# A change to a kernel

A Trainium2 kernel in Tile. Each change is traced through the code before it is run; then its result is given, and at the end why.

## The inputs

From the reference program:

~~~python
D_MODEL = 1024
BATCH = 1
SEQ = 1024
DEPTH = 1
N_META = 16
GDN_HEADS = D_MODEL // 256
GDN_DK = 128
GDN_DV = 128
FOX_HEADS = D_MODEL // 128
FOX_DH = 64
D_MIX = GDN_HEADS * GDN_DV + FOX_HEADS * FOX_DH
CONV_K = 4
CHUNK = 64
BLOCK_Q = 128
D_FF = -(-8 * D_MODEL // (3 * 256)) * 256
EPS = 1e-6
MASK_VALUE = -1e30
GDN_QKV = 2 * GDN_HEADS * GDN_DK + GDN_HEADS * GDN_DV
IN_SIZES = (GDN_HEADS * GDN_DK, GDN_HEADS * GDN_DK, GDN_HEADS * GDN_DV, GDN_HEADS * GDN_DV,
            GDN_HEADS, GDN_HEADS,
            FOX_HEADS * FOX_DH, FOX_HEADS * FOX_DH, FOX_HEADS * FOX_DH, FOX_HEADS)
D_IN = sum(IN_SIZES)
IN_SPLITS = tuple(int(s) for s in np.cumsum(IN_SIZES)[:-1])
kernel_name = "hymba_gdn_fox_hybrid_layer"
_drawn_inputs = setup_inputs
def setup_inputs(seed: int = 0) -> dict:
    key = jax.random.key(seed)
    ks = jax.random.split(key, 15)
    nrm = jax.random.normal
    dt = jnp.exp(jax.random.uniform(ks[6], (DEPTH, GDN_HEADS), minval=math.log(1e-3), maxval=math.log(1e-1)))
    return {
        "x": nrm(ks[0], (BATCH, SEQ, D_MODEL), jnp.float32),
        "meta_tokens": nrm(ks[1], (N_META, D_MODEL), jnp.float32),
        "attn_norm_w": 1.0 + 0.02 * nrm(ks[2], (DEPTH, D_MODEL), jnp.float32),
        "w_in": nrm(ks[3], (DEPTH, D_MODEL, D_IN), jnp.float32) * D_MODEL ** -0.5,
        "conv_w": nrm(ks[4], (DEPTH, CONV_K, GDN_QKV), jnp.float32) * CONV_K ** -0.5,
        "a_log": jnp.log(jax.random.uniform(ks[5], (DEPTH, GDN_HEADS), minval=1.0, maxval=16.0)),
        "dt_bias": dt + jnp.log(-jnp.expm1(-dt)),
        "gdn_norm_w": 1.0 + 0.02 * nrm(ks[7], (DEPTH, GDN_DV), jnp.float32),
        "fgate_b": 2.0 + 0.5 * nrm(ks[8], (DEPTH, FOX_HEADS), jnp.float32),
        "w_out": nrm(ks[9], (DEPTH, D_MIX, D_MODEL), jnp.float32) * D_MIX ** -0.5,
        "ffn_norm_w": 1.0 + 0.02 * nrm(ks[10], (DEPTH, D_MODEL), jnp.float32),
        "w_gate": nrm(ks[11], (DEPTH, D_MODEL, D_FF), jnp.float32) * D_MODEL ** -0.5,
        "w_up": nrm(ks[12], (DEPTH, D_MODEL, D_FF), jnp.float32) * D_MODEL ** -0.5,
        "w_down": nrm(ks[13], (DEPTH, D_FF, D_MODEL), jnp.float32) * D_FF ** -0.5,
        "final_norm_w": 1.0 + 0.02 * nrm(ks[14], (D_MODEL,), jnp.float32),
    }
def setup_inputs(seed=0):
    import zlib
    import numpy as np
    out = dict(_drawn_inputs(seed))
    spreads = {}
    factors = {'attn_norm_w': 3.374, 'gdn_norm_w': 6.799, 'ffn_norm_w': 11.542, 'final_norm_w': 8.258}
    for name, (base, spread) in spreads.items():
        noise = np.random.default_rng([zlib.crc32(name.encode()), seed]).standard_normal(out[name].shape)
        drawn = base * np.exp(spread * noise) if base else spread * noise
        out[name] = __import__('jax').numpy.asarray(drawn.astype(out[name].dtype))
    for name, factor in factors.items():
        out[name] = (out[name] * factor).astype(out[name].dtype)
    return out
~~~

## The kernel

This version passes the check below. Parts that the changes do not touch are left out, as marked.

~~~python
import math
from contextlib import ExitStack
import concourse.bass as bass
import concourse.tile as tile
from concourse import mybir
from concourse._compat import with_exitstack
from concourse.masks import make_identity
F32 = mybir.dt.float32
F32R = mybir.dt.float32r
AF = mybir.ActivationFunctionType
ALU = mybir.AluOpType
AX = mybir.AxisListType
P = 128
D = 1024
KT = D // P
NM = 16
S = 1024
T = NM + S
NT = S // P
GH = 4
FH = 8
DH = 64
DFF = 2816
NFF = DFF // P
EPS = 1e-6
WMAX = 1056
GQ, GK, GV, GZ, FQ, FK, FV = 0, 512, 1024, 1536, 2056, 2568, 3080
# ... lines 28 to 33 stand in the diff
                     dbg=None, stop=99):
    nc = tc.nc
    x, out, w_in, conv_w = x[0], out[0], w_in[0], conv_w[0]
    w_out, w_gate, w_up, w_down = w_out[0], w_gate[0], w_up[0], w_down[0]
    w_in_v = w_in.rearrange("(k p) n -> p k n", p=P)
    def dump(name, ap):
        if dbg and name in dbg:
            nc.sync.dma_start(dbg[name], ap)
    const = ctx.enter_context(tc.tile_pool(name="const", bufs=1))
    dram = ctx.enter_context(tc.tile_pool(name="dram", bufs=1, space=bass.MemoryType.DRAM))
# ... lines 44 to 46 left out
    def ps_mm(name):
        return bank("mm", MMB, name)
    def ps_s(name):
        return bank("sp", 2, name)
    def ps_t(name):
        return bank("tp", 5 - MMB, name)
    def ps_v(name):
        return bank("pv", 1, name)
    ident = const.tile([P, P], F32, name="ident")
    make_identity(nc, ident)
    ones = const.tile([P, P], F32, name="ones")
    nc.gpsimd.memset(ones, 1.0)
    triu = const.tile([P, P], F32, name="triu")
    nc.gpsimd.memset(triu, 1.0)
    nc.gpsimd.affine_select(triu, triu, pattern=[[1, P]], compare_op=ALU.is_ge, fill=0.0,
                            base=0, channel_multiplier=-1)
    mhalf = const.tile([P, 32], F32, name="mhalf")
    nc.gpsimd.memset(mhalf, -0.5)
# ... lines 65 to 73 stand in the diff
    k_d = dram.tile([4, P, 2, T], F32, name="k_d")
    v_d = dram.tile([FH, T, P], F32, name="v_d")
    c_d = dram.tile([FH, T], F32, name="c_d")
    o_d = dram.tile([12, P, S], F32, name="o_d")
    ri_d = dram.tile([FH, S], F32, name="ri_d")
    wraw = ctx.enter_context(tc.tile_pool(name="wraw", bufs=2))
    wsp = ctx.enter_context(tc.tile_pool(name="wsp", bufs=4))
    def split(dst_hi, dst_lo, src):
        nc.scalar.copy(dst_hi, src)
        nc.vector.tensor_sub(dst_lo, src, dst_hi.bitcast(F32))
    def load_w(parts, name):
        n = sum(m for _, m in parts)
        raw = wraw.tile([P, WMAX], F32, tag="raw", name=f"raw_{name}")
# ... lines 87 to 93 left out
        hi = wsp.tile([P, WMAX], F32R, tag="whi", name=f"whi_{name}")
        lo = wsp.tile([P, WMAX], F32R, tag="wlo", name=f"wlo_{name}")
        split(hi[:, :n], lo[:, :n], raw[:, :n])
        return hi, lo
    def win_block(c0, n, name):
        ws = ([], [])
        for i in range(2):
            k0 = KT // 2 * i
            hl = load_w([(w_in_v[:, k0:k0 + KT // 2, c0:c0 + n], KT // 2 * n)], f"{name}_{i}")
            for o, t in zip(ws, hl):
                o.extend(t[:, n * k:n * k + n] for k in range(KT // 2))
        return ws
    def mm3(dst, pairs):
        n = len(pairs)
        for i, (lh, ll, rh, rl) in enumerate(pairs):
# ... lines 109 to 114 stand in the diff
    def bcast(ap, shape):
        return ap.to_broadcast(shape) if hasattr(ap, "to_broadcast") else ap.broadcast_to(shape)
    uctx = ExitStack()
    upool = uctx.enter_context(tc.tile_pool(name="upool", bufs=1, side="right"))
    uh = upool.tile([P, KT, T], F32R, name="uh")
    ul = upool.tile([P, KT, T], F32R, name="ul")
    gpool = ctx.enter_context(tc.tile_pool(name="gpool", bufs=1))
    pre = ExitStack()
# ... lines 123 to 126 left out
    def norm_to(src, rows, wb, hi, lo, col, pool, nm):
# ... lines 128 to 134 left out
        for g in range(2):
            pt = ps_t(f"pt_{nm}_{g}")
# ... lines 137 to 142 left out
    def tok_cols(t):
        return (0, NM) if t < 0 else (NM + P * t, P)
    def proj_tm(t, w, c0, n, name, tag=ps_mm):
        col, rows = tok_cols(t)
        acc = tag(name)
        mm3(acc[:rows, :n], [(uh[:, k, col:col + rows], ul[:, k, col:col + rows],
                              w[0][k][:, c0:c0 + n], w[1][k][:, c0:c0 + n]) for k in range(KT)])
        return acc
    def proj_fm(w, m0, c0, n, name):
        acc = ps_mm(name)
        mm3(acc[:, :n], [(w[0][k][:, m0:m0 + P], w[1][k][:, m0:m0 + P],
                          uh[:, k, c0:c0 + n], ul[:, k, c0:c0 + n]) for k in range(KT)])
        return acc
    gt = gpool.tile([P, NT + 1, 8], F32, name="gt")
    fr = gpool.tile([P, NT + 1, FH], F32, name="fr")
    nc.gpsimd.memset(gt[:, NT], 0.0)
    nc.gpsimd.memset(fr[:, NT], 0.0)
    zp = pre.enter_context(tc.tile_pool(name="zp", bufs=3))
    def load_norm(t):
        rows = NM if t < 0 else P
# ... lines 163 to 167 left out
    for t in range(NT):
# ... lines 169 to 171 left out
        acc = proj_tm(t, w, 0, 264, f"z1_{t}")
        nc.vector.tensor_copy(gt[:, t], acc[:, 256:264])
        zt = zp.tile([P, 256], F32, tag="zt", name=f"zt1_{t}")
        nc.scalar.activation(zt, acc[:, :256], AF.Silu)
        nc.sync.dma_start(rec_d[t, :, 7, 2:4], zt.rearrange("p (h c) -> p h c", h=2))
    load_norm(-1)
    dump("uh", uh.bitcast(F32))
    dump("ul", ul.bitcast(F32))
    acc = proj_tm(-1, w, 256, 8, "zg")
    nc.vector.tensor_copy(gt[:NM, NT], acc[:NM, :8])
    pre.close()
    def softplus(y, n, nm):
        sh = [P, NT + 1, n]
        a = gpool.tile(sh, F32, name=f"spa_{nm}")
        b = gpool.tile(sh, F32, name=f"spb_{nm}")
        u = gpool.tile(sh, F32, name=f"spu_{nm}")
        l = gpool.tile(sh, F32, name=f"spl_{nm}")
        V = nc.vector
        V.scalar_tensor_tensor(a, y, -1.0, y, op0=ALU.mult, op1=ALU.min)
        nc.scalar.activation(a, a, AF.Exp)
        V.tensor_scalar(u, a, 1.0, None, op0=ALU.add)
        nc.scalar.activation(l, u, AF.Ln)
        V.scalar_tensor_tensor(b, u, -1.0, a, op0=ALU.add, op1=ALU.subtract)
        V.reciprocal(u, u)
        V.tensor_mul(b, b, u)
        V.tensor_sub(l, l, b)
        V.tensor_scalar(a, y, 0.0, None, op0=ALU.max)
        V.tensor_add(l, l, a)
        return l
    NS = NT + 1
    gsm = gpool.tile([P, 16], F32, name="gsm")
# ... lines 203 to 210 left out
    beta = gpool.tile([P, NS, GH], F32, name="beta")
    nbeta = gpool.tile([P, NS, GH], F32, name="nbeta")
    nc.scalar.activation(beta, gt[:, :, 0:4], AF.Exp, scale=-1.0)
    nc.vector.tensor_scalar(beta, beta, 1.0, None, op0=ALU.add)
# ... lines 215 to 233 left out
    egl = gpool.tile([P, NS, GH], F32, name="egl")
    negc_ = gpool.tile([P, NS, GH], F32, name="negegc")
    nc.scalar.activation(egc, gcs, AF.Exp)
    nc.vector.tensor_scalar(negc_, egc, -1.0, None, op0=ALU.mult)
    nc.vector.tensor_sub(kdec, gla, gcs)
    nc.scalar.activation(kdec, kdec, AF.Exp)
    nc.scalar.activation(egl, gla, AF.Exp)
    gch = gpool.tile([P, GH, NT], F32, name="gch")
    nc.vector.tensor_copy(gch, gcs[:, 0:NT].rearrange("p t h -> p h t"))
    pg2 = ps_t("pg2")
    nc.tensor.transpose(pg2[:32, :P], gch.rearrange("p h t -> p (h t)"), ident)
    gct = gpool.tile([32, P], F32, name="gct")
    nc.vector.tensor_copy(gct, pg2[:32, :P])
    nc.sync.dma_start(gc_d.rearrange("h (t c) -> (h t) c", c=P), gct)
    nc.tensor.transpose(pg2[:GH, P:P + NM], gcs[:NM, NT, :], ident[:NM, :NM])
    gcmt = gpool.tile([GH, NM], F32, name="gcmt")
    nc.vector.tensor_copy(gcmt, pg2[:GH, P:P + NM])
    gcm_d = dram.tile([GH, NM], F32, name="gcm_d")
    nc.sync.dma_start(gcm_d, gcmt)
    gcmr = gpool.tile([NM, GH, NM], F32, name="gcmr")
    nc.sync.dma_start(gcmr, gcm_d.partition_broadcast(NM))
    dump("beta", beta)
    dump("gcs", gcs)
# ... lines 257 to 260 left out
    fp = uctx.enter_context(tc.tile_pool(name="fp", bufs=2, side="right"))
    gpc = ExitStack()
    gp = gpc.enter_context(tc.tile_pool(name="gp", bufs=1))
# ... lines 264 to 271 left out
    rq = gpool.tile([P, GH, NT], F32, name="rq")
    rk = gpool.tile([P, GH, NS], F32, name="rk")
    recv = rec_d.rearrange("t p o h c -> p o h t c")
    def conv_silu(w, m0, m, dst, nm):
        xt = gp.tile([P, 3 + T], F32, tag="cx", bufs=2, name=f"cx_{nm}")
        nc.gpsimd.memset(xt[:, 0:3], 0.0)
        for c0, n in TCH:
            acc = proj_fm(w, m0, c0, n, f"pj_{nm}_{c0}")
# ... lines 280 to 286 left out
    def tr8(src, nm):
        pts = []
        for g in range(2):
            pt = ps_t(f"tr_{nm}_{g}")
# ... lines 291 to 297 left out
    def gdn_pre(h, kq, vt):
# ... lines 299 to 302 left out
        for g, pt in enumerate(tr8(kq[:, 0], f"k{h}")):
# ... lines 304 to 306 left out
        pt = ps_t(f"trm_{h}")
        nc.tensor.transpose(pt[:NM, 0:P], kq[:, 0, 0:NM], ident)
        nc.tensor.transpose(pt[:NM, P:2 * P], vt[:, 0:NM], ident)
        mkv = gp.tile([NM, 2, P], F32, tag="mkv", name=f"mkv_{h}")
# ... lines 311 to 314 left out
        for g, pt in enumerate(tr8(kq[:, 1], f"q{h}")):
# ... lines 316 to 328 left out
        rkr = gp.tile([P, T], F32, tag="rkr", name=f"rkr_{h}")
        nc.sync.dma_start(rkr, rk_d[h].partition_broadcast(P))
        nc.vector.tensor_mul(kq[:, 0], kq[:, 0], rkr)
        gcr = gp.tile([P, NT, P], F32, tag="gcr", name=f"gcr_{h}")
# ... lines 333 to 338 left out
        na = gp.tile([P, NT, P], F32, tag="na", name=f"na_{h}")
        nc.gpsimd.affine_select(na, e, pattern=[[0, NT], [-1, P]], compare_op=ALU.is_gt, fill=0.0,
                                base=0, channel_multiplier=1)
        nc.gpsimd.affine_select(e, e, pattern=[[0, NT], [1, P]], compare_op=ALU.is_ge, fill=0.0,
                                base=0, channel_multiplier=-1)
        for g in range(4):
# ... lines 345 to 350 left out
            for i in range(2):
                t = 2 * g + i
                nc.vector.scalar_tensor_tensor(na[:, t], pqv[:, i, 0], nbeta[:, t, h:h + 1], na[:, t],
                                               op0=ALU.mult, op1=ALU.mult)
            nc.vector.tensor_mul(e[:, 2 * g:2 * g + 2], pqv[:, :, 1], e[:, 2 * g:2 * g + 2])
        kf = gp.tile([P, NT], F32, tag="kf", name=f"kf_{h}")
        nc.vector.tensor_mul(kf, rk[:, h, 0:NT], kdec[:, 0:NT, h])
        nc.gpsimd.tensor_tensor(ktok, ktok, kf[:, :, None].broadcast_to([P, NT, P]), op=ALU.mult)
        vtok = gp.tile([P, NT, P], F32, tag="sq", name=f"vtok_{h}")
        for g, pt in enumerate(tr8(vt, f"v{h}")):
            nc.scalar.copy(vtok[:, 4 * g:4 * g + 4], v3(pt, 4))
# ... lines 362 to 368 stand in the diff
        nc.sync.dma_start(recv[:, 2, h], vtok)
        nc.sync.dma_start(recv[:, 1, h], v3(kq[:, 0, NM:T]))
        nc.sync.dma_start(recv[:, 5, h], gcr)
        pm = ps_t(f"pm_{h}")
        nc.tensor.matmul(pm[:NM, :NM], kq[:, 0, 0:NM], kq[:, 0, 0:NM], start=True, stop=True)
        em = gp.tile([NM, NM], F32, tag="em", name=f"em_{h}")
        nc.vector.tensor_scalar(em, gcmr[:, h], gcs[:NM, NT, h:h + 1], None, op0=ALU.subtract)
        nc.vector.scalar_tensor_tensor(em, em, -1.0, em, op0=ALU.mult, op1=ALU.min)
        nc.scalar.activation(em, em, AF.Exp)
        nc.gpsimd.affine_select(em, em, pattern=[[-1, NM]], compare_op=ALU.is_gt, fill=0.0,
                                base=0, channel_multiplier=1)
        nc.vector.scalar_tensor_tensor(nam[:, h], pm[:NM, :NM], nbeta[:NM, NT, h:h + 1], em,
                                       op0=ALU.mult, op1=ALU.mult)
# ... lines 382 to 387 stand in the diff
        vts = [gp.tile([P, T], F32, tag="vt", bufs=2, name=f"vt_{2 * hp + i}") for i in range(2)]
        w = win_block(GK + c, 256, f"gk{hp}")
        for i in range(2):
            conv_silu(w, P * i, 4 + 2 * hp + i, kqs[i][:, 0], f"k{hp}{i}")
        w = win_block(GQ + c, 256, f"gq{hp}")
        for i in range(2):
            conv_silu(w, P * i, 2 * hp + i, kqs[i][:, 1], f"q{hp}{i}")
        w = win_block(GV + c, 256, f"gv{hp}")
        for i in range(2):
# ... lines 397 to 403 stand in the diff
    gpc.close()
    if stop <= 2:
        uctx.close()
# ... lines 407 to 586 stand in the diff
        nc.sync.dma_start(ra, rec_d[t, :, 1:3])
        rb = sp.tile([P, 2, GH, P], F32, tag="rb", bufs=2, name=f"rb_{t}")
        nc.sync.dma_start(rb, rec_d[t, :, 3:5])
        rc = sp.tile([P, 2, GH, P], F32, tag="rc", bufs=2, name=f"rc_{t}")
        nc.sync.dma_start(rc, rec_d[t, :, 5:7])
        zt = sp.tile([P, GH, P], F32, tag="zt", bufs=2, name=f"zt_{t}")
        nc.sync.dma_start(zt, rec_d[t, :, 7])
# ... lines 594 to 627 stand in the diff
        nc.scalar.activation(sq, oc, AF.Square)
        os = sp.tile([P, 4, GH], F32, tag="os", bufs=2, name=f"os_{t}")
        V.tensor_reduce(os[:, 0], sq, AX.X, ALU.add)
        rqs = os[:, 3]
        V.tensor_scalar(rqs, rq[:, :, t], P ** -0.5, None, op0=ALU.mult)
        V.tensor_mul(os[:, 1], os[:, 0], rqs)
        V.tensor_mul(os[:, 1], os[:, 1], rqs)
        inv_rms(os[:, 2], os[:, 1], GH, 1.0 / P, os[:, 0])
        V.tensor_mul(os[:, 2], os[:, 2], rqs)
# ... lines 637 to 648 stand in the diff
    def att_head(h):
        m, hb = h // 2, h % 2
        rows = slice(DH * hb, DH * hb + DH)
        kk = ak.tile([P, 2, T], F32R, tag="kk", bufs=2, name=f"kk_{h}")
        sa = ak.tile([P, S], F32R, tag="sa", bufs=2, name=f"sa_{h}")
        for i in range(2):
            half = slice(DH * i, DH * i + DH)
            nc.sync.dma_start(sa[half].bitcast(F32), q_d[m, i, rows])
            nc.sync.dma_start(kk[half].bitcast(F32), k_d[m, rows])
        cr = ap_.tile([P, T], F32, tag="cr", bufs=2, name=f"cr_{h}")
        nc.sync.dma_start(cr, c_d[h].partition_broadcast(P))
        vt = ap_.tile([P, NT, P], F32R, tag="vt", bufs=2, name=f"avt_{h}")
        nc.sync.dma_start(vt.bitcast(F32), v_d[h, NM:T].rearrange("(t p) d -> p t d", p=P))
        vmt = ak.tile([NM, P], F32R, tag="vmt", bufs=2, name=f"avm_{h}")
        nc.sync.dma_start(vmt.bitcast(F32), v_d[h, 0:NM])
        for g in range(NT // GRP):
            att_group(g, h, m, rows, kk, sa, cr, vt, vmt)
    def att_group(g, h, m, rows, kk, sa, cr, vt, vmt):
        nk = GRP * (g + 1)
        nm = f"{g}_{h}"
        pts = []
        for j in range(GRP * g, nk):
            n = NM + P * (j + 1)
            pr = ap_.tile([P, NM + P * nk], F32, tag=f"pr{g}", bufs=5, name=f"pr_{nm}_{j}")
# ... lines 673 to 694 left out
        po = ps_v(f"po_{nm}")
        for kt in range(-1, nk):
            c0, rows_k = (0, NM) if kt < 0 else (NM + P * kt, P)
            j0 = max(0, kt - GRP * g)
            pt = ps_t(f"pt_{nm}_{kt}")
# ... lines 700 to 710 left out
        for i in range(2):
            nc.sync.dma_start(o_d[GH + 4 * i + m, rows, 512 * g:512 * g + 512], oa[DH * i:DH * i + DH])
    def att_sums(h):
        rr = ap_.tile([P, NT], F32, tag="rr", bufs=2, name=f"rr_{h}")
        V.reciprocal(rr, rsum[:, h])
        pt = ps_t(f"prr_{h}")
        nc.tensor.transpose(pt[:NT, :P], rr, ident)
# ... lines 718 to 730 stand in the diff
        nc.scalar.activation(dst, src, AF.Square, accum_out=sst[:, 0:1])
        inv_rms(sst[:, 2:3], sst[:, 0:1], 1, 1.0 / D, sst[:, 1:2])
# ... lines 733 to 742 stand in the diff
    ogl = wo.tile([P, 4, S], F32R, name="ogl")
    for tt in range(NT):
        of = wo.tile([P, 4, P], F32, tag="of", bufs=2, name=f"ofg_{tt}")
        cols = slice(P * tt, P * tt + P)
        nc.sync.dma_start(of, o_d[0:4, :, cols].rearrange("k p c -> p k c"))
        split(ogh[:, :, cols], ogl[:, :, cols], of)
    wvs = {}
    def wout_gdn(nb, tt):
# ... lines 751 to 758 left out
        cols, nbc = slice(P * tt, P * tt + P), slice(512 * nb, 512 * nb + 512)
        ht = wo.tile([P, 512], F32, tag="ht", bufs=3, name=f"ht_{tt}_{nb}")
        nc.sync.dma_start(ht, x[cols, nbc])
        acc = ps_mm(f"wog_{tt}_{nb}")
        mm3(acc, [(ogh[:, k, cols], ogl[:, k, cols], wv[0][k], wv[1][k]) for k in range(4)])
# ... lines 764 to 770 stand in the diff
            wout_gdn(*fills.pop(0))
    dump("og", o_d[0:GH])
    dump("of", o_d[GH:])
    wo0c.close()
    atc.close()
    akc.close()
    hp_ = ctx.enter_context(tc.tile_pool(name="hp", bufs=1))
    u2h = hp_.tile([P, KT, S], F32R, name="u2h")
    u2l = hp_.tile([P, KT, S], F32R, name="u2l")
    with tc.tile_pool(name="wo1", bufs=1, side="right") as wo:
# ... lines 781 to 785 left out
            of = wo.tile([P, 8, P], F32, tag="of", bufs=2, name=f"of_{tt}")
# ... lines 787 to 799 left out
        for nb in range(2):
            hi, lo = (wo.tile([P, 4, 512], F32R, name=f"wof{q}{nb}") for q in "hl")
            for i in range(2):
                raw = wraw.tile([P, WMAX], F32, tag="raw", name=f"raw_wof{nb}{i}")[:, :1024]
# ... lines 804 to 808 left out
        for tt in range(NT):
# ... lines 810 to 814 left out
            for nb in range(2):
                wv = wfs[nb]
                acc = ps_mm(f"wof_{tt}_{nb}")
# ... lines 818 to 823 left out
            for g in range(2):
                pt = ps_t(f"u2t_{tt}_{g}")
# ... lines 826 to 842 left out
    for f0 in range(0, NFF, GF):
# ... lines 844 to 867 left out
        for tt in range(NT):
            tc_ = slice(P * tt, P * tt + P)
            for nb in range(2):
                cols = slice(512 * nb, 512 * nb + 512)
                acc = ps_t(f"d_{f0}_{tt}_{nb}")
# ... lines 873 to 892 left out
    for i, (shape, dtype) in enumerate(_OUTS):
# ... lines 894 to 899 left out
~~~

## The check

Each version is built for the chip and then run in the instruction-level simulator with its race detector on. The run must end, and the outputs must be finite and agree with the reference within bounds. A version can fail by a data race, a semaphore race, a deadlock, NaN or inf, wrong values, a read of memory that it has not written, or a refusal by the build. The simulator fills memory that was never written with NaN and refuses most reads of bytes that still belong to an earlier tile. Tile gives a tile its slot at its first write; tiles of one tag take their slots in the order in which the code first writes them, while other ready work may be reordered; a deadlock over slots is found when the kernel is built.

## Change 1, to the kernel above

~~~diff
--- before.py
+++ after.py
@@ -28,6 +28,41 @@
 TCH = ((0, 348), (348, 346), (694, 346))
 GRP = 4
 MMB = 2
+LV0 = 85.0
+class PeOrder:
+    def __init__(self):
+        self.t = 0.0
+        self.eng = {"act": 0.0, "dve": 0.0, "pool": 0.0}
+        self.chains = []
+        self.fill = None
+    def pe(self, us):
+        self.t += us
+        return self.t
+    def on(self, eng, us, ready=None):
+        self.eng[eng] = max(self.eng[eng], self.t) + us
+        return max(self.eng[eng], (self.t if ready is None else ready) + us) + 0.12
+    def add(self, gen, ready=0.0, front=False):
+        self.chains.insert(0 if front else len(self.chains), [gen, ready])
+    def step_fill(self):
+        if self.fill is not None and next(self.fill, "end") == "end":
+            self.fill = None
+        return self.fill is not None
+    def run(self, until):
+        while not until():
+            due = [c for c in self.chains if c[1] <= self.t]
+            if not due and self.step_fill():
+                continue
+            if not due:
+                if not self.chains:
+                    return
+                due = [min(self.chains, key=lambda c: c[1])]
+                self.t = max(self.t, due[0][1])
+            c = due[0]
+            r = next(c[0], None)
+            if r is None:
+                self.chains.remove(c)
+            else:
+                c[1] = r
 @with_exitstack
 def tile_hymba_layer(ctx, tc, x, meta, attn_norm_w, w_in, conv_w, a_log, dt_bias, gdn_norm_w,
                      fgate_b, w_out, ffn_norm_w, w_gate, w_up, w_down, final_norm_w, out,
@@ -65,9 +100,8 @@
     gc_d = dram.tile([GH, S], F32, name="gc_d")
     rk_d = dram.tile([GH, T], F32, name="rk_d")
     rec_d = dram.tile([NT, P, 8, GH, P], F32, name="rec_d")
-    ad_d = dram.tile([4, GH, NT, 32, 32], F32, name="ad_d")
-    td_d = dram.tile([4, GH, NT, 32, 32], F32, name="td_d")
-    ud_d = dram.tile([4, GH, NT, 32, 32], F32, name="ud_d")
+    ad_d = dram.tile([2, 4, 2, NT, 32, 32], F32, name="ad_d")
+    ud_d = dram.tile([2, 4, 2, NT, 32, 32], F32, name="ud_d")
     am_d = dram.tile([GH, NM, NM], F32, name="am_d")
     um_d = dram.tile([GH, NM, NM], F32, name="um_d")
     q_d = dram.tile([4, 2, P, S], F32, name="q_d")
@@ -109,6 +143,14 @@
             nc.tensor.matmul(dst, lh, rh, start=(i == 0), stop=False)
             nc.tensor.matmul(dst, lh, rl, start=False, stop=False)
             nc.tensor.matmul(dst, ll, rh, start=False, stop=(i == n - 1))
+    od = PeOrder()
+    def mm3g(dst, pairs, us):
+        n = len(pairs)
+        for i, (lh, ll, rh, rl) in enumerate(pairs):
+            for a, b, first, last in ((lh, rh, i == 0, False), (lh, rl, False, False), (ll, rh, False, i == n - 1)):
+                nc.tensor.matmul(dst, a, b, start=first, stop=last)
+                od.pe(us)
+                yield
     def inv_rms(dst, ssq, n, scale, tmp):
         nc.vector.tensor_scalar(tmp, ssq, scale, EPS, op0=ALU.mult, op1=ALU.add)
         nc.gpsimd.tensor_tensor(dst, tmp, mhalf[:tmp.shape[0], :n], op=ALU.pow)
@@ -362,7 +404,7 @@
         nc.vector.tensor_mul(gcr, gcr, v3(kq[:, 1, NM:T]))
         nc.sync.dma_start(recv[:, 0, h], na)
         for b in range(4):
-            nc.sync.dma_start(ad_d[b, h].rearrange("t i j -> i t j"),
+            nc.sync.dma_start(ad_d[h // 2, b, h % 2].rearrange("t i j -> i t j"),
                               na[32 * b:32 * b + 32, :, 32 * b:32 * b + 32])
         nc.sync.dma_start(recv[:, 6, h], e)
         nc.sync.dma_start(recv[:, 4, h], ktok)
@@ -382,6 +424,28 @@
         nc.vector.tensor_mul(kf[:NM, 0:1], rk[:NM, h, NT:NS], kdec[:NM, NT, h:h + 1])
         nc.vector.tensor_scalar(mkv[:, 0], mkv[:, 0], kf[:NM, 0:1], None, op0=ALU.mult)
         nc.sync.dma_start(mkv_d[h], mkv)
+    V = nc.vector
+    def invert(a, u, pr, n, rows):
+        for i in range(1, n):
+            m = rows(i)
+            V.tensor_tensor(pr[:, 0:m, 0:i + 1], u[:, 0:m, 0:i + 1],
+                            a[:, i:i + 1, 0:i + 1].broadcast_to([u.shape[0], m, i + 1]), op=ALU.mult)
+            V.tensor_reduce(u[:, 0:m, i], pr[:, 0:m, 0:i + 1], AX.X, ALU.add)
+    def invert_blocks(hp):
+        ad = gp.tile([P, T], F32, tag="rkr", name=f"ad_{hp}")[:, :1024]
+        adv = ad.rearrange("p (i j) -> p i j", i=32)
+        up = gp.tile([P, NT, P], F32, tag="gcr", name=f"up_{hp}").rearrange("p t c -> p (t c)")
+        u, pr = up[:, :512], up[:, 512:]
+        for q in range(2):
+            nc.sync.dma_start(adv[64 * q:64 * q + 64], ad_d[hp].rearrange("b h t i j -> (b h t) i j"))
+        nc.gpsimd.memset(ad[:, 0:1024:33], 1.0)
+        nc.gpsimd.memset(u, 0.0)
+        for q in range(2):
+            nc.gpsimd.memset(u[64 * q:64 * q + 64, q:512:34], 1.0)
+        u3, pr3 = (z.rearrange("p (j k) -> p j k", j=16) for z in (u, pr))
+        invert(adv, u3, pr3, 32, lambda i: (i + 1) // 2)
+        for q in range(2):
+            nc.sync.dma_start(ud_d[hp].rearrange("b h t (j q) k -> q (b h t) j k", q=2)[q], u3[64 * q:64 * q + 64])
     for hp in range(2):
         c = 2 * P * hp
         kqs = [gp.tile([P, 2, T], F32, tag="kq", bufs=3, name=f"kq_{2 * hp + i}") for i in range(2)]
@@ -397,7 +461,17 @@
             conv_silu(w, P * i, 8 + 2 * hp + i, vts[i], f"v{hp}{i}")
         for i in range(2):
             gdn_pre(2 * hp + i, kqs[i], vts[i])
+        invert_blocks(hp)
     nc.sync.dma_start(am_d.rearrange("h i j -> i h j"), nam)
+    am = gp.tile([GH, NM, NM], F32, name="am")
+    nc.sync.dma_start(am, am_d)
+    um, pm_ = (gp.tile([GH, NM, NM], F32, name=f"um{i}") for i in range(2))
+    for z, v in ((am, None), (um, 0.0)):
+        if v is not None:
+            nc.gpsimd.memset(z, v)
+        nc.gpsimd.memset(z.rearrange("p j k -> p (j k)")[:, 0:NM * NM:NM + 1], 1.0)
+    invert(am, um, pm_, NM, lambda i: i + 1)
+    nc.sync.dma_start(um_d, um)
     dump("rec", rec_d)
     dump("nam", nam)
     dump("rq", rq)
@@ -407,180 +481,139 @@
         return
     akc = ExitStack()
     ak = akc.enter_context(tc.tile_pool(name="ak", bufs=1))
-    spf = ExitStack()
-    sf = spf.enter_context(tc.tile_pool(name="sf", bufs=1))
-    V = nc.vector
-    def invert(a, n, npart, nm):
-        u = sf.tile([npart, n, n], F32, name=f"inv_{nm}")
-        pr = sf.tile([npart, n, n], F32, name=f"invp_{nm}")
-        nc.gpsimd.memset(u, 0.0)
-        nc.gpsimd.memset(u.rearrange("p j k -> p (j k)")[:, 0:n * n:n + 1], 1.0)
-        for i in range(1, n):
-            V.tensor_tensor(pr[:, 0:i, 0:i], u[:, 0:i, 0:i],
-                            a[:, i:i + 1, 0:i].broadcast_to([npart, i, i]), op=ALU.mult)
-            V.tensor_reduce(u[:, 0:i, i], pr[:, 0:i, 0:i], AX.X, ALU.add)
-        return u
-    am = sf.tile([GH, NM, NM], F32, name="am")
-    nc.sync.dma_start(am, am_d)
-    um = invert(am, NM, GH, "m")
-    nc.sync.dma_start(um_d, um)
-    ad = sf.tile([P, 32, 32], F32, name="ad")
-    nc.sync.dma_start(ad, ad_d.rearrange("b h t i j -> (b h t) i j"))
-    u32 = invert(ad, 32, P, "r")
-    t32 = sf.tile([P, 32, 32], F32, name="t32")
-    V.tensor_copy(t32, u32.rearrange("p j k -> p k j"))
-    nc.sync.dma_start(ud_d.rearrange("b h t j k -> (b h t) j k"), u32)
-    nc.sync.dma_start(td_d.rearrange("b h t j k -> (b h t) j k"), t32)
-    spf.close()
     lvc = ExitStack()
     lp = lvc.enter_context(tc.tile_pool(name="lp", bufs=1))
     tb = lp.tile([P, GH, NT, 32], F32, name="tb")
     ubk = lp.tile([P, GH, NT, 32], F32, name="ubk")
-    for b in range(4):
-        r = slice(32 * b, 32 * b + 32)
-        nc.sync.dma_start(ubk[r], ud_d[b].rearrange("h t j k -> j h t k"))
-        if b % 2 == 0:
-            nc.sync.dma_start(tb[r], td_d[b].rearrange("h t j k -> j h t k"))
     def b3(col):
-        return col[:, :, None].broadcast_to([col.shape[0], GH, P])
-    LB = 4
-    def levels(t0):
-        na = lp.tile([P, LB, GH, P], F32, tag="na", bufs=2, name=f"na_{t0}")
-        nc.sync.dma_start(na, rec_d[t0:t0 + LB, :, 0].rearrange("t p h c -> p t h c"))
-        u = lp.tile([P, LB, GH, P], F32, tag="u", bufs=2, name=f"u_{t0}")
+        return col[:, :, None].broadcast_to([col.shape[0], col.shape[1], P])
+    def levels(hp):
+        na = lp.tile([P, 2, NT, P], F32, tag="na", bufs=2, name=f"na_{hp}")
+        hs_ = slice(2 * hp, 2 * hp + 2)
+        for b in range(4):
+            r = slice(32 * b, 32 * b + 32)
+            for i in range(2):
+                nc.sync.dma_start(ubk[r, 2 * hp + i], ud_d[hp, b, i].rearrange("t j k -> j t k"))
+        for i in range(2):
+            nc.sync.dma_start(na[:, i], rec_d[:, :, 0, 2 * hp + i].rearrange("t p c -> p t c"))
+        V.transpose(tb[:, hs_].rearrange("p h t c -> p (h t c)"), ubk[:, hs_].rearrange("p h t c -> p (h t c)"))
+        u = lp.tile([P, 2, NT, P], F32, tag="u", bufs=2, name=f"u_{hp}")
         nc.gpsimd.memset(u, 0.0)
         for b in range(4):
             r = slice(32 * b, 32 * b + 32)
             eng = nc.scalar.copy if b % 2 else V.tensor_copy
-            eng(u[r, :, :, r], ubk[r, :, t0:t0 + LB].rearrange("p h t k -> p t h k"))
-        y = lp.tile([P, LB, GH, 32], F32, tag="y", bufs=2, name=f"y_{t0}")
-        rq = [(slice(32 * b, 32 * b + 32), slice(32 * b + 32, 32 * b + 64), b) for b in (0, 2)]
-        v4 = lambda ap: ap.rearrange("p (i h c) -> p i h c", i=LB, h=GH)
-        py = v4(ps_s(f"py_{t0}"))
-        for r, q, b in rq:
-            for i in range(LB):
-                for h in range(GH):
-                    nc.tensor.matmul(py[r, i, h], na[q, i, h, r], u[q, i, h, q], start=True, stop=True,
+            eng(u[r, :, :, r], ubk[r, hs_])
+        y = lp.tile([P, 2, NT, 32], F32, tag="y", bufs=1, name=f"y_{hp}")
+        rq_ = [(slice(32 * b, 32 * b + 32), slice(32 * b + 32, 32 * b + 64), b) for b in (0, 2)]
+        v4 = lambda ap: ap.rearrange("p (h t c) -> p h t c", h=2, t=NT)
+        yield LV0
+        py = v4(ps_s(f"py_{hp}"))
+        for r, q, b in rq_:
+            for i in range(2):
+                for t in range(NT):
+                    nc.tensor.matmul(py[r, i, t], na[q, i, t, r], u[q, i, t, q], start=True, stop=True,
                                      tile_position=(32 * b + 32, 32 * b))
+                    od.pe(0.03)
             nc.scalar.copy(y[r], py[r])
-        py = v4(ps_s(f"pu_{t0}"))
-        for r, q, b in rq:
-            for i in range(LB):
-                for h in range(GH):
-                    nc.tensor.matmul(py[r, i, h], tb[r, h, t0 + i], y[r, i, h], start=True, stop=True,
+            rdy = od.on("act", 0.5)
+        yield rdy
+        py = v4(ps_s(f"pu_{hp}"))
+        for r, q, b in rq_:
+            for i in range(2):
+                for t in range(NT):
+                    nc.tensor.matmul(py[r, i, t], tb[r, 2 * hp + i, t], y[r, i, t], start=True, stop=True,
                                      tile_position=(32 * b, 32 * b))
+                    od.pe(0.03)
             V.tensor_copy(u[r, :, :, q], py[r])
+            rdy = od.on("dve", 0.6)
+        yield rdy
         lo, hi = slice(0, 64), slice(64, 128)
-        for i in range(LB):
-            p2 = ps_s(f"py2_{t0}_{i}").rearrange("p (a h c) -> p a h c", a=2, h=GH)
-            for h in range(GH):
-                nc.tensor.transpose(p2[lo, 0, h], u[lo, i, h, lo], ident[lo, lo])
-            for h in range(GH):
-                nc.tensor.matmul(p2[lo, 1, h], na[hi, i, h, lo], u[hi, i, h, hi], start=True, stop=True,
-                                 tile_position=(64, 0))
-            t2 = lp.tile([64, 2, GH, 64], F32, tag="t2", bufs=2, name=f"t2_{t0}_{i}")
+        t2s = {}
+        def up2(i, t0):
+            h = 2 * hp + i
+            p2 = ps_s(f"py2_{h}_{t0}").rearrange("p (a t c) -> p a t c", a=2, t=4)
+            for t in range(4):
+                nc.tensor.transpose(p2[lo, 0, t], u[lo, i, t0 + t, lo], ident[lo, lo])
+            for t in range(4):
+                nc.tensor.matmul(p2[lo, 1, t], na[hi, i, t0 + t, lo], u[hi, i, t0 + t, hi],
+                                 start=True, stop=True, tile_position=(64, 0))
+            od.pe(0.7)
+            t2 = lp.tile([64, 2, 4, 64], F32, tag="t2", bufs=2, name=f"t2_{h}_{t0}")
             nc.scalar.copy(t2, p2[lo])
-            p3 = ps_t(f"py3_{t0}_{i}").rearrange("p (a h c) -> p a h c", a=2, h=GH)
-            for h in range(GH):
-                nc.tensor.matmul(p3[lo, 0, h], t2[:, 0, h], t2[:, 1, h], start=True, stop=True,
+            t2s[i, t0] = t2, od.on("act", 0.5)
+        def up3(i, t0):
+            h, ts = 2 * hp + i, slice(t0, t0 + 4)
+            t2, _ = t2s[i, t0]
+            p3 = ps_t(f"py3_{h}_{t0}").rearrange("p (a t c) -> p a t c", a=2, t=4)
+            for t in range(4):
+                nc.tensor.matmul(p3[lo, 0, t], t2[:, 0, t], t2[:, 1, t], start=True, stop=True,
                                  tile_position=(0, 0))
-            V.tensor_copy(u[lo, i, :, hi], p3[lo, 0])
-            ub = lp.tile([P, GH, P], F32, tag="ub", bufs=2, name=f"ub_{t0}_{i}")
-            nc.gpsimd.tensor_tensor(ub, u[:, i], b3(beta[:, t0 + i]), op=ALU.mult)
-            nc.sync.dma_start(rec_d[t0 + i, :, 3], ub)
-    for t in range(0, NT, LB):
-        levels(t)
-    lvc.close()
+            od.pe(0.45)
+            V.tensor_copy(u[lo, i, ts, hi], p3[lo, 0])
+            od.on("dve", 0.35)
+            ub = lp.tile([P, 4, P], F32, tag="ub", bufs=2, name=f"ub_{h}_{t0}")
+            nc.gpsimd.tensor_tensor(ub, u[:, i, ts], b3(beta[:, ts, h]), op=ALU.mult)
+            nc.sync.dma_start(rec_d[ts, :, 3, h].rearrange("t p c -> p t c"), ub)
+        seq = [(i, t0) for i in range(2) for t0 in range(0, NT, 4)]
+        for n, it in enumerate(seq):
+            up2(*it)
+            if n:
+                yield t2s[seq[n - 1]][1]
+                up3(*seq[n - 1])
+                yield od.t + 0.3
+        yield t2s[seq[-1]][1]
+        up3(*seq[-1])
+        lv_left.discard(hp)
     scc = ExitStack()
-    sp = scc.enter_context(tc.tile_pool(name="sp", bufs=1))
     st = {}
-    mtc = ExitStack()
-    mp = mtc.enter_context(tc.tile_pool(name="mp", bufs=1))
-    mkv = mp.tile([NM, GH, 2, P], F32, name="mkv")
+    mkv = ak.tile([NM, GH, 2, P], F32, name="mkv")
     nc.sync.dma_start(mkv, mkv_d.rearrange("h s a c -> s h a c"))
-    umt = mp.tile([NM, GH, NM], F32, name="umt")
+    umt = ak.tile([NM, GH, NM], F32, name="umt")
     nc.sync.dma_start(umt, um_d.rearrange("h j k -> j h k"))
+    def proj_tmg(acc, t, w, n):
+        col, rows = tok_cols(t)
+        yield from mm3g(acc[:rows, :n], [(uh[:, k, col:col + rows], ul[:, k, col:col + rows], w[0][k][:, :n],
+                                          w[1][k][:, :n]) for k in range(KT)], n / 2400)
     def fox_proj(base, dst, chunks, off, scale, nm):
         for b in range(2):
             w = win_block(base + 256 * b, 256, f"{nm}{b}")
             for i in range(2):
                 m = 2 * b + i
                 for c0, n in chunks:
-                    acc = proj_fm(w, P * i, c0, n, f"pj_{nm}{m}_{c0}")
+                    acc = ps_mm(f"pj_{nm}{m}_{c0}")
+                    yield from mm3g(acc[:, :n], [(w[0][k][:, P * i:P * i + P], w[1][k][:, P * i:P * i + P],
+                                                  uh[:, k, c0:c0 + n], ul[:, k, c0:c0 + n])
+                                                 for k in range(KT)], n / 2400)
+                    od.on("act", n / 1200)
+                    od.on("dve", n / 900)
                     hl = fp.tile([P, 2, 512], F32R, tag="fhl", name=f"fhl_{nm}{m}_{c0}")
                     nc.scalar.activation(hl[:, 0, :n], acc[:, :n], AF.Copy, scale=scale)
                     nc.vector.scalar_tensor_tensor(hl[:, 1, :n], acc[:, :n], scale, hl[:, 0, :n].bitcast(F32),
                                                    op0=ALU.mult, op1=ALU.subtract)
                     nc.sync.dma_start(dst(m)[:, :, c0 - off:c0 - off + n], hl[:, :, :n].bitcast(F32))
-    w = win_block(GZ, 256, "z0")
-    for t in range(NT):
-        acc = proj_tm(t, w, 0, 256, f"z0_{t}")
-        zt = fp.tile([P, 256], F32, tag="fvt", name=f"zt0_{t}")
-        nc.scalar.activation(zt, acc[:, :256], AF.Silu)
-        nc.sync.dma_start(rec_d[t, :, 7, 0:2], zt.rearrange("p (h c) -> p h c", h=2))
-    for b in (1, 0):
-        n = 256 + 8 * b
-        w = win_block(FV + 256 * b, n, f"fv{b}")
-        for t in range(-1, NT):
-            col, rows = tok_cols(t)
-            acc = proj_tm(t, w, 0, n, f"fv{b}_{t}")
-            vt = fp.tile([P, 4, 2, DH], F32R, tag="fvt", name=f"fvt{b}_{t}")
-            av = acc[:rows, :256].rearrange("p (h d) -> p h d", d=DH)
-            split(vt[:rows, :, 0], vt[:rows, :, 1], av)
-            nc.sync.dma_start(v_d[4 * b:4 * b + 4, col:col + rows].rearrange("h t d -> t h d"),
-                              vt[:rows].rearrange("p h a d -> p h (a d)").bitcast(F32))
-            if b:
-                nc.vector.tensor_copy(fr[:rows, NT if t < 0 else t], acc[:rows, 256:264])
-    yf = gpool.tile([P, NS, FH], F32, name="yf")
-    nc.vector.scalar_tensor_tensor(yf, fr, -1.0, gsm[:, None, 8:16].broadcast_to([P, NS, FH]),
-                                   op0=ALU.mult, op1=ALU.subtract)
-    lf = softplus(yf, FH, "f")
-    cs = gpool.tile([P, NS, FH], F32, name="cs")
-    pc = ps_t("pc")
-    nc.tensor.matmul(pc[:, 0:64], triu, lf[:, 0:NT, :], start=True, stop=True)
-    nc.tensor.matmul(pc[:, 64:128], ones, lf[:, 0:NT, :], start=True, stop=True)
-    nc.tensor.matmul(pc[:, 128:136], ones[:NM, :], lf[:NM, NT, :], start=True, stop=True)
-    nc.tensor.matmul(pc[:NM, 136:144], triu[:NM, :NM], lf[:NM, NT, :], start=True, stop=True)
-    car = gpool.tile([P, NT + 1, FH], F32, name="car")
-    nc.vector.tensor_copy(car[:, 0], pc[:, 128:136])
-    for t in range(NT):
-        nc.vector.tensor_add(car[:, t + 1], car[:, t], pc[:, 64 + 8 * t:72 + 8 * t])
-    nc.vector.tensor_add(cs[:, 0:NT], car[:, 0:NT], pc[:, 0:64].rearrange("p (t h) -> p t h", h=FH))
-    nc.vector.tensor_copy(cs[:NM, NT], pc[:NM, 136:144])
-    ccol = gpool.tile([P, FH, NT], F32, name="ccol")
-    nc.vector.tensor_copy(ccol, cs[:, 0:NT].rearrange("p t h -> p h t"))
-    pc2 = ps_t("pc2")
-    nc.tensor.transpose(pc2[:64, :P], ccol.rearrange("p h t -> p (h t)"), ident)
-    nc.tensor.transpose(pc2[:FH, P:P + NM], cs[:NM, NT, :], ident[:NM, :NM])
-    crow = gpool.tile([64, P + NM], F32, name="crow")
-    nc.vector.tensor_copy(crow[:, :P], pc2[:64, :P])
-    nc.vector.tensor_copy(crow[:FH, P:], pc2[:FH, P:P + NM])
-    nc.sync.dma_start(c_d[:, NM:T].rearrange("h (t c) -> h t c", c=P), crow[:, :P])
-    nc.sync.dma_start(c_d[:, 0:NM], crow[:FH, P:])
-    fox_proj(FK, lambda m: k_d[m], TCH, 0, 1.0, "fk")
-    fox_proj(FQ, lambda m: q_d[m].rearrange("a p c -> p a c"), ((NM, 512), (NM + 512, 512)), NM, -DH ** -0.5, "fq")
-    uctx.close()
-    dump("v", v_d)
-    if stop <= 3:
-        return
+    def scan():
+        nc.sync.dma_start(gnw, gdn_norm_w[0].partition_broadcast(P))
+        yield from meta_state()
+        for t in range(NT):
+            yield from chunk(t)
     def meta_state():
-        ub = mp.tile([NM, GH, NM], F32, name="ubm")
+        ub = ak.tile([NM, GH, NM], F32, name="ubm")
         V.tensor_mul(ub, umt, beta[:NM, NT, :, None].broadcast_to([NM, GH, NM]))
         pv = ps_s("pvm")
         for h in range(GH):
             nc.tensor.matmul(pv[:NM, P * h:P * h + P], ub[:, h], mkv[:, h, 1], start=True, stop=True)
+        od.pe(0.5)
         vn = sp.tile([P, GH, P], F32, tag="vn", bufs=2, name="vnm")[:NM]
         nc.scalar.copy(vn, pv[:NM].rearrange("p (h c) -> p h c", h=GH))
+        yield od.on("act", 0.5)
         pd = ps_s("pdm")
         for h in range(GH):
             nc.tensor.matmul(pd[:, P * h:P * h + P], mkv[:, h, 0], vn[:, h], start=True, stop=True)
         s0 = sp.tile([P, GH, P], F32, tag="state", bufs=2, name="s_m")
         nc.scalar.copy(s0, pd.rearrange("p (h c) -> p h c", h=GH))
         st["s"] = s0
-    meta_state()
-    mtc.close()
-    gnw = sp.tile([P, P], F32, name="gnw")
-    nc.sync.dma_start(gnw, gdn_norm_w[0].partition_broadcast(P))
+        od.pe(0.5)
+        yield od.on("act", 0.5)
     def chunk(t):
         h3 = lambda ap: ap.rearrange("p (h c) -> p h c", h=GH)
         ra = sp.tile([P, 2, GH, P], F32, tag="ra", bufs=2, name=f"ra_{t}")
@@ -594,34 +627,42 @@
         kt, vtk, ub, ktd, qt, qkd = ra[:, 0], ra[:, 1], rb[:, 0], rb[:, 1], rc[:, 0], rc[:, 1]
         nc.gpsimd.tensor_tensor(zt, zt, gnw[:, None, :].broadcast_to([P, GH, P]), op=ALU.mult)
         s = st["s"]
-        p1 = ps_mm(f"p1_{t}")
+        p1 = ps_s(f"p1_{t}")
         for h in range(GH):
             nc.tensor.matmul(p1[:, P * h:P * h + P], kt[:, h], s[:, h], start=True, stop=True)
+        od.pe(0.87)
         r = sp.tile([P, GH, P], F32, tag="r", bufs=1, name=f"r_{t}")
         for h in range(GH):
             V.scalar_tensor_tensor(r[:, h], p1[:, P * h:P * h + P], negc_[:, t, h:h + 1], vtk[:, h],
                                    op0=ALU.mult, op1=ALU.add)
-        p2n = ps_mm(f"pvn_{t}")
+        yield od.on("dve", 1.1)
+        p2n = ps_s(f"pvn_{t}")
         for h in range(GH):
             nc.tensor.matmul(p2n[:, P * h:P * h + P], ub[:, h], r[:, h], start=True, stop=True)
         vn = sp.tile([P, GH, P], F32, tag="vn", bufs=2, name=f"vn_{t}")
+        od.pe(0.87)
         nc.scalar.copy(vn, h3(p2n))
+        yield od.on("act", 0.5)
         if t < NT - 1:
             sg = sp.tile([P, GH, P], F32, tag="sg", bufs=1, name=f"sg_{t}")
             nc.gpsimd.tensor_tensor(sg, s, b3(egl[:, t]), op=ALU.mult)
-            pd = ps_mm(f"pd_{t}")
+            pd = ps_s(f"pd_{t}")
             for h in range(GH):
                 nc.tensor.matmul(pd[:, P * h:P * h + P], ktd[:, h], vn[:, h], start=True, stop=True)
             s1 = sp.tile([P, GH, P], F32, tag="state", bufs=2, name=f"s_{t}")
             V.tensor_add(s1, h3(pd), sg)
             st["s"] = s1
-        po = ps_mm(f"po_{t}")
+            od.pe(0.87)
+        rdy = od.on("dve", 0.6)
+        po = ps_t(f"po_{t}")
         for h in range(GH):
             nc.tensor.matmul(po[:, P * h:P * h + P], qt[:, h], s[:, h], start=True, stop=False)
             nc.tensor.matmul(po[:, P * h:P * h + P], qkd[:, h], vn[:, h], start=False, stop=True)
         oc = sp.tile([P, GH, P], F32, tag="oc", bufs=2, name=f"oc_{t}")
+        od.pe(1.73)
         nc.scalar.copy(oc, h3(po))
-        return oc, zt
+        od.add(chunk_out(t, oc, zt), od.on("act", 0.5))
+        yield rdy
     def chunk_out(t, oc, zt):
         h3 = lambda ap: ap.rearrange("p (h c) -> p h c", h=GH)
         sq = sp.tile([P, GH, P], F32, tag="osq", bufs=1, name=f"osq_{t}")
@@ -637,12 +678,87 @@
         on = sp.tile([P, GH, P], F32, tag="on", bufs=1, name=f"on_{t}")
         V.tensor_tensor(on, oc, b3(os[:, 2]), op=ALU.mult)
         nc.gpsimd.tensor_tensor(on, on, zt, op=ALU.mult)
-        pt = ps_mm(f"ot_{t}")
+        od.on("dve", 0.9)
+        od.on("act", 1.0)
+        yield od.on("pool", 1.2) + 3.0
+        od.pe(0.43)
+        pt = ps_t(f"ot_{t}")
         for h in range(GH):
             nc.tensor.transpose(pt[:, P * h:P * h + P], on[:, h], ident)
         ot = sp.tile([P, GH, P], F32, tag="ot", bufs=1, name=f"ott_{t}")
         nc.scalar.copy(ot, h3(pt))
         nc.sync.dma_start(o_d[0:GH, :, P * t:P * t + P].rearrange("h p c -> p h c"), ot)
+        outs_left.discard(t)
+    ccol = gpool.tile([P, FH, NT], F32, name="ccol")
+    def fox():
+        w = win_block(GZ, 256, "z0")
+        for t in range(NT):
+            acc = ps_mm(f"z0_{t}")
+            yield from proj_tmg(acc, t, w, 256)
+            zt = fp.tile([P, 256], F32, tag="fvt", name=f"zt0_{t}")
+            nc.scalar.activation(zt, acc[:, :256], AF.Silu)
+            nc.sync.dma_start(rec_d[t, :, 7, 0:2], zt.rearrange("p (h c) -> p h c", h=2))
+        for b in (1, 0):
+            n = 256 + 8 * b
+            w = win_block(FV + 256 * b, n, f"fv{b}")
+            for t in range(-1, NT):
+                col, rows = tok_cols(t)
+                acc = ps_mm(f"fv{b}_{t}")
+                yield from proj_tmg(acc, t, w, n)
+                vt = fp.tile([P, 4, 2, DH], F32R, tag="fvt", name=f"fvt{b}_{t}")
+                av = acc[:rows, :256].rearrange("p (h d) -> p h d", d=DH)
+                split(vt[:rows, :, 0], vt[:rows, :, 1], av)
+                nc.sync.dma_start(v_d[4 * b:4 * b + 4, col:col + rows].rearrange("h t d -> t h d"),
+                                  vt[:rows].rearrange("p h a d -> p h (a d)").bitcast(F32))
+                if b:
+                    nc.vector.tensor_copy(fr[:rows, NT if t < 0 else t], acc[:rows, 256:264])
+        yf = gpool.tile([P, NS, FH], F32, name="yf")
+        nc.vector.scalar_tensor_tensor(yf, fr, -1.0, gsm[:, None, 8:16].broadcast_to([P, NS, FH]),
+                                       op0=ALU.mult, op1=ALU.subtract)
+        lf = softplus(yf, FH, "f")
+        cs = gpool.tile([P, NS, FH], F32, name="cs")
+        pc = ps_v("pc")
+        nc.tensor.matmul(pc[:, 0:64], triu, lf[:, 0:NT, :], start=True, stop=True)
+        nc.tensor.matmul(pc[:, 64:128], ones, lf[:, 0:NT, :], start=True, stop=True)
+        nc.tensor.matmul(pc[:, 128:136], ones[:NM, :], lf[:NM, NT, :], start=True, stop=True)
+        nc.tensor.matmul(pc[:NM, 136:144], triu[:NM, :NM], lf[:NM, NT, :], start=True, stop=True)
+        car = gpool.tile([P, NT + 1, FH], F32, name="car")
+        nc.vector.tensor_copy(car[:, 0], pc[:, 128:136])
+        for t in range(NT):
+            nc.vector.tensor_add(car[:, t + 1], car[:, t], pc[:, 64 + 8 * t:72 + 8 * t])
+        nc.vector.tensor_add(cs[:, 0:NT], car[:, 0:NT], pc[:, 0:64].rearrange("p (t h) -> p t h", h=FH))
+        nc.vector.tensor_copy(cs[:NM, NT], pc[:NM, 136:144])
+        nc.vector.tensor_copy(ccol, cs[:, 0:NT].rearrange("p t h -> p h t"))
+        pc2 = ps_v("pc2")
+        nc.tensor.transpose(pc2[:64, :P], ccol.rearrange("p h t -> p (h t)"), ident)
+        nc.tensor.transpose(pc2[:FH, P:P + NM], cs[:NM, NT, :], ident[:NM, :NM])
+        crow = gpool.tile([64, P + NM], F32, name="crow")
+        nc.vector.tensor_copy(crow[:, :P], pc2[:64, :P])
+        nc.vector.tensor_copy(crow[:FH, P:], pc2[:FH, P:P + NM])
+        nc.sync.dma_start(c_d[:, NM:T].rearrange("h (t c) -> h t c", c=P), crow[:, :P])
+        nc.sync.dma_start(c_d[:, 0:NM], crow[:FH, P:])
+        yield from fox_proj(FK, lambda m: k_d[m], TCH, 0, 1.0, "fk")
+        yield from fox_proj(FQ, lambda m: q_d[m].rearrange("a p c -> p a c"), ((NM, 512), (NM + 512, 512)), NM, -DH ** -0.5, "fq")
+    lv_left, outs_left = {0, 1}, set(range(NT))
+    for hp in range(2):
+        od.add(levels(hp), LV0)
+    od.fill = fox()
+    peo = ExitStack()
+    peo.enter_context(tc.manual_schedule(engines={mybir.EngineType.PE}))
+    od.run(lambda: not lv_left)
+    lvc.close()
+    sp = scc.enter_context(tc.tile_pool(name="sp", bufs=1))
+    gnw = sp.tile([P, P], F32, name="gnw")
+    od.add(scan(), od.t + 4.0, front=True)
+    od.run(lambda: not outs_left)
+    scc.close()
+    while od.step_fill():
+        pass
+    peo.close()
+    uctx.close()
+    dump("v", v_d)
+    if stop <= 3:
+        return
     atc = ExitStack()
     ap_ = atc.enter_context(tc.tile_pool(name="ap", bufs=1, side="right"))
     rsum = ap_.tile([P, FH, NT], F32, name="rsum")
@@ -718,13 +834,6 @@
         rt = ap_.tile([NT, P], F32, tag="rt", bufs=2, name=f"rt_{h}")
         V.tensor_copy(rt, pt[:NT, :P])
         nc.sync.dma_start(ri_d[h].rearrange("(j c) -> j c", c=P), rt)
-    prev = None
-    for t in range(NT):
-        cur = chunk(t)
-        if prev:
-            chunk_out(t - 1, *prev)
-        prev = cur
-    chunk_out(NT - 1, *prev)
     h_d = dram.tile([NT, P, D], F32, name="h_d")
     def norm2(src, wb, dst, pool, nm):
         sst = pool.tile([P, 4], F32, tag="st2", bufs=2, name=f"st2_{nm}")
@@ -733,10 +842,6 @@
         V.scalar_tensor_tensor(dst, src, sst[:, 2:3], wb, op0=ALU.mult, op1=ALU.mult)
     def wout_w(k0, nb):
         return w_out[P * k0:P * k0 + 256, 512 * nb:512 * nb + 512].rearrange("(k p) n -> p k n", p=P)
-    FILL0 = 3
-    for h in range(FILL0):
-        att_head(h)
-    scc.close()
     wo0c = ExitStack()
     wo = wo0c.enter_context(tc.tile_pool(name="wo0", bufs=1))
     ogh = wo.tile([P, 4, S], F32R, name="ogh")
@@ -764,7 +869,7 @@
         V.tensor_add(ht, acc, ht)
         nc.sync.dma_start(h_d[tt, :, nbc], ht)
     fills = [(nb, tt) for nb in range(2) for tt in range(NT)]
-    for h in range(FILL0, FH):
+    for h in range(FH):
         att_head(h)
         left = FH - h
         for _ in range(-(-len(fills) // left)):
~~~

### Trace

1. Hunks in order.
- `PeOrder`, `LV0`: Python ordering of generators, no buffers.
- `ad_d`, `ud_d` become `[2,4,2,NT,32,32]`; `td_d` goes.
- `mm3g`: `mm3` yielding after each matmul.
- `ad_d` store reindexed.
- New `invert`, `invert_blocks` on gp tags "rkr", "gcr".
- `invert_blocks(hp)` per pair; `am`, `um0`, `um1` in gp.
- `levels(hp)` as generator, `tb` by `V.transpose`; `mkv`, `umt`, `ubm` in `ak`; `scan`.
- `chunk`: `p1`, `pvn`, `pd` to "sp", `po` to "tp".
- `chunk_out`: `ot` to "tp"; `fox()` with `pc`, `pc2` on "pv"; driver under `manual_schedule` for PE; pools closed.
- Old chunk loop and `FILL0` removed; heads run 0..7.

2. `ad_d` layout. Writer `ad_d[h // 2, b, h % 2]` covers every index over h 0..3, b 0..3. Reader `(b h t)` is 4·2·8 = 64 rows, loaded at partitions 0 and 64. Both heads are stored before `invert_blocks(hp)`. `ad` takes 4096 of the 4160 bytes of tag "rkr"; `up` is 4096 bytes like `gcr`. All readers of `rkr_{h}` and `gcr_{h}` are issued earlier, so bufs=1 frees.

3. `invert_blocks` arithmetic. Diagonal step 33: 32 elements, last 1023. Half q holds rows j = 2j'+q; its one sits at 32j'+2j'+q = 34j'+q, and `q:512:34` gives 16 elements for both q (last 510, 511). `m = (i+1)//2`. i=1: m=1; q=0 row 0 gets u00·a10 + 0; q=1 row 1 is the diagonal, u[1,1]·a[1,1] = 1, preserved by the unit diagonal. i=2: m=1, rows 0 and 1; row 2 is untouched. i=31: m=16, `pr[:,0:16,0:32]` fills 512 exactly. Column i is zero before its update for j<i, so the extra term vanishes. `(j q)` puts row 2j'+q back in place. The meta call with `rows=i+1` covers j≤i with unit diagonal on `am`, written after its DMA. Both tensor inputs start at partition 0.

4. `tb`. The Trainium skill, VectorE: DVE Perf Modes, states that this transpose works on independent 32×32 blocks. On `[128, 512]` that gives `tb[32b+k,h,t,j] = ubk[32b+j,h,t,k]`, the content of the old `t32`. `ubk[:, hs_]` is fully loaded first: 4 quadrants × 2 heads.

5. PSUM row tiles in `levels`. `py` gets row tile 32 into quadrant 0 and row tile 96 into quadrant 2. `p2` takes transposes from row tile 0 and matmuls from row tile 64 in quadrants 0–1 of one bank. The Trainium skill, PSUM — Partial Sum Buffer, says different row tiles must not write a bank at once. These instructions, positions and their back-to-back order are unchanged, four and four, so the diff adds no new pairing; every matmul has `start=True, stop=True`, so no open group loses bits. `mm3g` groups stay open across yields, but on "mm", which chains no longer use.

6. Driver timeline. The fill runs to t≥85: z0 costs 8·24·256/2400 = 20.5, fv1 9·24·0.11 = 23.8, fv0 23.0, total 67.3; fk chunks cost about 3.5 each, so t=85 falls inside fk. Both `levels` prologues are traced then. Tags `na`, `u` have two slots for two pairs.

7. Can `y` with `bufs=1` deadlock under a fixed PE order? Each generator yields `LV0` again, so `levels(0)` remains first due: prologue, then `py_0` ("sp" slot A), copies into `y_0`, yields rdy > t (t +0.96, rdy ≈ t+0.62). `due` then holds `levels(1)` with ready 85.0 ≤ t. It runs its prologue, yields 85.0, and is due again since no PE time passed. It issues `py_1` ("sp" slot B) with `nc.scalar.copy(y[r], py[r])` into `y_1`. `y_1` needs the slot of `y_0`, freed only after the `pu_0` matmuls. `pu_0` comes after `py_1` on PE and needs an "sp" slot: slot A, freed once both copies `py_0`→`y_0` finish, and those precede. The `py_1` matmuls: b=0 writes quadrant 0, then the copy to `y_1[0:32]` reads `py_1`, then b=2 matmuls write the same tile in quadrant 2.

8. Does the b=2 write wait for that copy? Accesses to one bank within a tile by two engines are serialized. The ACT read of `py_1[0:32]` is traced before the b=2 matmuls, so those matmuls wait for it. Timing check: within `levels(1)` there is no yield between b=0 and b=2, so `pu_0` cannot be traced between them. The cycle is:
- copy into `y_1[0:32]` needs the single "y" slot, held by `y_0`;
- `y_0` is released after `pu_0` matmuls read `y[r, i, t]`;
- `pu_0` sits behind the b=2 matmuls of `py_1` in the PE order fixed by `manual_schedule`;
- those matmuls wait for the copy into `y_1[0:32]`, same bank.
The passing code had `bufs=2` on `y` and free PE ordering; both are removed here. The cycle holds on any timing, provided the same-bank edge spans quadrants. Were it tracked per quadrant, `py_1` would complete, `pu_0` would run in slot A, and `y_0` would free. How `manual_schedule` binds PE is not printed; the Trainium skill does not say.

9. Rest of `levels`, if reached. `pu_1` needs slot B, freed after `y_1` copies, which follow `pu_0`. `t2` has two slots with two interleaved chains: `up2(0,0)` yields nothing at n=0, so `levels(0)` writes two `t2` before its first `up3`. `levels(1)` then issues `up2` twice after `levels(0)`'s first `up3`; its `p2` tiles need "sp" slots, freed by the copies to `levels(0)`'s `t2`, and `up3` uses "tp". The third `t2` copy takes the slot freed by that `up3`, and the fourth waits on `up3` matmuls later on PE, but its own two `p2` fit the two slots, so PE reaches `levels(0)`'s next step, an `up2`. That `up2` of `levels(0)` needs an "sp" slot held by `levels(1)`'s first `p2`, whose copy needs a `t2` slot, freed by `levels(0)`'s first `up3`. This closes.

10. Scan. `gnw`, `sp` are bound before `scan` starts. `rec_d` fields 3 and 7 are written earlier in trace order: `levels` done, z0 done by t=20.5. `pv`/`pd` in `meta_state` and `p1`, `pvn`, `pd` rotate two "sp" slots, each drained by ACT or DVE without later PE work. `oc`, `zt` have two slots: `chunk_out(t)` is added behind `scan`; `oc_{t+2}` needs `chunk_out(t)`'s non-PE work, traced at its first step when `scan` is waiting. `on_{t+1}` needs transposes of `chunk_out(t)`, issued earlier.

11. Space. `lp` holds tb, ubk 4 KiB each, na, u 16 KiB each, y 2, t2 4, ub 4: about 50 KiB, now live beside `upool` (65 KiB), `fp` and weight pools, as earlier when `uctx` was open. `sp` was also opened before `uctx.close()`, though first written after it. Other pool sizes are left out, so the total cannot be formed.

12. Weighing. The arithmetic and layouts close. The one fault followed to its end is the cycle of steps 7–8 over the single "y" slot, which the build would find when assigning slots. A refusal for space in step 11 is possible but unsupported by printed totals. The forecast is a deadlock, tempered by the granularity of the same-bank edge.

Verdict before the run: it deadlocks (chance of passing: 35 in 100).

### Result

The version deadlocked.

~~~text
DeadlockException: Deadlock detected!
Tile raw_fq1_0_4712 (needed by I-4713, InstDMACopy from kernel.py::126) is waiting for a slot of tag 'raw' of pool 'wraw' (bufs=2); all of that tag's slots are held by raw_fq0_0_4575, raw_fq0_1_4581.
Tile whi_fq0_0_4577 (needed by I-4579, InstTensorCopy from kernel.py::116) is waiting for a slot of tag 'whi' of pool 'wsp' (bufs=4); all of that tag's slots are held by whi_fk0_0_3326, whi_fk0_1_3332, whi_fk1_0_3855, whi_fk1_1_3861.
Tile avm_2_5557 (needed by I-5558, InstDMACopy from kernel.py::779) is waiting for a slot of tag 'vmt' of pool 'ak' (bufs=2); all of that tag's slots are held by avm_0_4895, avm_1_5232.
Tile y_1_3557 (needed by I-3575, InstTensorCopy from kernel.py::517) is waiting for a slot of tag 'y' of pool 'lp' (bufs=1); all of that tag's slots are held by y_0_3503.
If the tiles on a line above must be live at the same time, raise bufs= for their tag or give some of them another tag.
  line 1001, in kernel: with tile.TileContext(nc, schedule_with_timeline_sim=True) as tc:
~~~

## Trying a fix

Steps 7 and 8 found this: y_1_3557 waits at I-3575 for the one slot of tag 'y', held by y_0_3503. The other three lines queue behind the blocked PE order. Two slots are needed; tag "ub" has two, each 2048 bytes, unused until later.

~~~diff
--- before.py
+++ after.py
@@ -504,5 +504,5 @@
             eng = nc.scalar.copy if b % 2 else V.tensor_copy
             eng(u[r, :, :, r], ubk[r, hs_])
-        y = lp.tile([P, 2, NT, 32], F32, tag="y", bufs=1, name=f"y_{hp}")
+        y = lp.tile([P, 2, NT, 32], F32, tag="ub", bufs=2, name=f"y_{hp}")
         rq_ = [(slice(32 * b, 32 * b + 32), slice(32 * b + 32, 32 * b + 64), b) for b in (0, 2)]
         v4 = lambda ap: ap.rearrange("p (h t c) -> p h t c", h=2, t=NT)
~~~

`y_0` and `y_1` take the two "ub" slots, so `py_1` drains and PE reaches `pu_0`. Later `ub` tiles wait only for the `pu` matmuls or their own DMAs. Pool `lp` shrinks by 2048 bytes. Counting the interleaved `up2` and `up3` calls, two "t2" and two "sp" slots suffice. The remaining risks are the unprinted space total and a fault in the scan or attention part that the first one hid. Chance of passing: 72 in 100.

The patched version passed the check.

The pass confirms that a second slot for `y` clears the stall, and that the slots of "t2" and "sp" and the space suffice; the patched version was not run on a chip. It does not isolate the same-bank wait of step 8. The patch cures the fault for the check and adds no PE order. It gives up separate slots: the first `ub` tiles must wait until the `y` tiles are released. The printed code shows no other place to mend.

## Why change 1 failed

The rule comes from the code and the message: two tiles of one tag need two slots when the release of the first stands, in a fixed PE order, behind PE work that waits for the first write of the second. Here that work is the b=2 matmuls of `py_1`, which wait for the copy into `y_1[0:32]`. The Trainium skill, PSUM — Partial Sum Buffer, demands separation only per bank × quadrant. Before the change, `bufs=2` on `y` and a PE order left free protected these lines.

On a chip. The build stops while the instructions are being ordered, so no program exists and nothing reaches a chip.

The trace in hindsight. Step 8 decided it, after step 7 put `py_1` ahead of `pu_0`. Step 7 is slightly off in "rdy ≈ t+0.62": with no backlog, the modelled ACT time is 0.98 after the stage's start (0.48 + 0.5), then 1.48 (max(0.98, 0.96) + 0.5), so rdy is 1.60 after the start, 0.64 past the new t. It is still above t, so the order drawn from it stands. The deadlock agrees with the cross-quadrant wait and the binding PE order, both doubts of step 8 that rest on unprinted builder behaviour. Step 11 rested on left-out pool sizes; no space refusal was reported. Step 9's closure over `t2` agrees with the pass of the patched version.

To carry over. When two instances of one generator are interleaved under a fixed PE order, count for every tag they share how many tiles are live between first write and last use, and compare with `bufs`. More tiles than slots is not yet a deadlock, as "t2" shows in step 9. It becomes one when the use that frees the slot stands behind an instruction that waits for the blocked first write.
